# A change to a kernel

A Trainium2 kernel in raw Bass. Each change is traced through the code before it is run; then its result is given, and at the end why.

## The inputs

From the reference program:

~~~python
D_MODEL = 1024
BATCH = 1
SEQ = 512
DEPTH = 2
HEAD_DIM = 64
GM_GROUPS = 4
GM_CHUNK = 128
GM_WIDTH = GM_GROUPS * HEAD_DIM
DA_HEADS = 4
DA_QK_DIM = HEAD_DIM // 2
DA_V_DIM = HEAD_DIM
DA_QK_WIDTH = DA_HEADS * 2 * DA_QK_DIM
DA_WIDTH = DA_HEADS * DA_V_DIM
NSA_HEADS = 8
NSA_KV_GROUPS = 2
NSA_WIDTH = NSA_HEADS * HEAD_DIM
NSA_KV_WIDTH = NSA_KV_GROUPS * HEAD_DIM
CMP_LEN = 32
CMP_STRIDE = 16
CMP_HIDDEN = 256
SLC_LEN = 64
SLC_TOPK = 16
WIN = 512
FORCE_BONUS = 1000.0
Q_BLOCK = 128
SLC_Q_BLOCK = 64
D_FF = 2816
ROPE_THETA = 10000.0
EPS = 1e-6
N_MOD = 9
D_MIX = GM_WIDTH + DA_WIDTH + NSA_WIDTH
IN_WIDTHS = (GM_WIDTH, GM_WIDTH,
             DA_QK_WIDTH, DA_QK_WIDTH, DA_WIDTH,
             NSA_WIDTH, NSA_KV_WIDTH, NSA_KV_WIDTH, NSA_KV_WIDTH,
             NSA_KV_WIDTH, NSA_KV_WIDTH, NSA_KV_WIDTH, 3 * NSA_HEADS)
D_IN = 2 * GM_WIDTH + 2 * DA_QK_WIDTH + DA_WIDTH + NSA_WIDTH + 6 * NSA_KV_WIDTH + 3 * NSA_HEADS
DEPTH_2 = 1
D_MIX_2 = D_MODEL
def setup_inputs(seed=0):
    out = dict(first_inputs(seed))
    for name, value in second_inputs(seed + 1).items():
        if name != "x":
            out[name + "_2"] = value
    return out
def setup_inputs(seed=0):
    import zlib
    import numpy as np
    out = dict(_drawn_inputs(seed))
    spreads = {}
    factors = {'gm_ln_g': 5.217, 'da_lambda': 8.0, 'da_sub_g': 4.984, 'nsa_cmp_pe': 28.253}
    for name, (base, spread) in spreads.items():
        noise = np.random.default_rng([zlib.crc32(name.encode()), seed]).standard_normal(out[name].shape)
        drawn = base * np.exp(spread * noise) if base else spread * noise
        out[name] = __import__('jax').numpy.asarray(drawn.astype(out[name].dtype))
    for name, factor in factors.items():
        out[name] = (out[name] * factor).astype(out[name].dtype)
    return out
~~~

## The kernel

This version passes the check below. Parts that the changes do not touch are left out, as marked.

~~~python
import math
from contextlib import ExitStack
import numpy as np
import concourse.bass as bass
from concourse import mybir
F32 = mybir.dt.float32
U32 = mybir.dt.uint32
F32R = mybir.dt.float32r
BF16 = mybir.dt.bfloat16
ALU = mybir.AluOpType
ACT = mybir.ActivationFunctionType
X = mybir.AxisListType.X
P = 128
D = 1024
S = 512
L = 2
KD = D // P
TT = S // P
FF = 2816
KF = FF // P
HD = 64
NC = (S - 32) // 16 + 1
# ... lines 23 to 35 left out
P_BADA, P_NG, P_LNG, P_BS, P_SUBG, P_LAMV, P_PE, P_ALL = 0, 72, 96, 352, 608, 609, 737, 769
# ... lines 37 to 39 left out
class Chain:
# ... lines 41 to 48 left out
    def wait(self):
        self.eng.wait_ge(self.sem, self.base + self.n)
        if self.passed is not None:
            self.eng.sem_inc(self.passed, 1)
# ... lines 53 to 55 left out
    def leave(self, turns):
        assert self.n == self.per, (self.n, self.per)
        self.base, self.n = 0, self.outer + turns * self.per
def semaphores(nc, ctx, names):
    sems = {}
    for n in names.split():
        n, _, many = n.partition("*")
        own = [ctx.enter_context(nc.semaphore(f"{n}{k}" if many else n)) for k in range(int(many or 1))]
        sems[n] = own if many else own[0]
    return sems
def clear(nc, sems):
    with nc.Block() as block:
        @block.sync
        def _(sp):
            for own in sems.values():
# ... lines 71 to 94 stand in the diff
        with nc.Block() as block:
# ... lines 96 to 117 stand in the diff
                for k in range(KD):
# ... lines 119 to 129 stand in the diff
                    pool.wait_ge(M["w_hi"], n + 1)
                    nc.gpsimd.tensor_tensor(T.wlo[:, n], T.wraw[:, n % 2], T.whi[:, n].bitcast(F32),
                                            ALU.subtract).then_inc(M["w_lo"], 1)
            @block.tensor
            def _(pe):
                pe.wait_ge(M["lc_const"], 16)
                for k in range(KD):
                    pe.wait_ge(M["n_sq"], k + 1)
                    nc.tensor.matmul(psN[:, :], T.const[:, C_ONES:C_ONES + P], sq[:, k % 2], start=k == 0,
                                     stop=k == KD - 1).then_inc(M["n_sum"], 1)
            @block.vector
            def _(dve):
                link = Chain(dve, M["m_ch"])
                link.add(nc.vector.memset(T.eps[:, 0:1], EPS))
# ... lines 144 to 158 stand in the diff
Q_SEMS = "n_sq n_acc n_sum n_root n_rstd "
class Stream:
    def __init__(self, nc, T, M, first):
        self.nc, self.T, self.M, self.first = nc, T, M, first
    def ahead(self, sp=None, act=None, pool=None, pe=None):
        if sp is not None:
            for j in range(2):
                sp.sem_inc(self.M["w_in"][j], 32)
        if act is not None:
            act.sem_inc(self.M["w_hi"], 3)
        if pool is not None:
            pool.sem_inc(self.M["w_lo"], 5)
        if pe is not None:
            pe.sem_inc(self.M["w_mm"], 4)
    def load(self, sp, i, j):
        sp.wait_ge(self.M["w_lo"], i * 4 + j + 1)
        sp.dma_start(self.T.wraw[:, j % 2], self.T.d["wts"][self.first + i * 4 + j]).then_inc(self.M["w_in"][j % 2], 16)
    def landed(self, sp, n):
        sp.wait_ge(self.M["w_in"][n % 2], 16 * (n // 2) + 16)
    def round(self, act, i, j):
        act.wait_ge(self.M["w_in"][j % 2], i * 32 + 16 * (j // 2) + 16)
        act.wait_ge(self.M["w_mm"], i * 4 + j + 1)
        self.nc.scalar.activation(self.T.whi[:, j % 4], self.T.wraw[:, j % 2], ACT.Copy).then_inc(self.M["w_hi"], 1)
    def rest(self, pool, i, j):
        pool.wait_ge(self.M["w_hi"], i * 4 + j + 1)
        self.nc.gpsimd.tensor_tensor(self.T.wlo[:, j % 4], self.T.wraw[:, j % 2], self.T.whi[:, j % 4].bitcast(F32),
                                     ALU.subtract).then_inc(self.M["w_lo"], 1)
    def products(self, j, c, out, xh, xl, first, last):
        w = slice(c * P, (c + 1) * P)
        hi, lo = self.T.whi[:, j % 4, w], self.T.wlo[:, j % 4, w]
# ... lines 189 to 202 stand in the diff
            pe.wait_ge(x_split, k + 1)
            for j in range(2):
                mm = self.products(j, k, out[:, j], xh[:, k], xl[:, k], k == 0, k == KD - 1)
                if k == KD - 1:
                    mm.then_inc(self.M["w_mm"], 1)
class Sums:
    def __init__(self, nc, T, M, acc, sq, ps):
        self.nc, self.T, self.M, self.acc, self.sq, self.ps = nc, T, M, acc, sq, ps
    def square(self, act, o, done):
        act.wait_ge(done, o + 1)
        if o >= 3:
            act.wait_ge(self.M["n_acc"], o - 2)
        out = self.acc if o == 0 else self.sq[:, o % 2]
        self.nc.scalar.activation(out, self.T.xT[:, o], ACT.Square).then_inc(self.M["n_sq"], 1)
    def add(self, pool, o):
        pool.wait_ge(self.M["n_sq"], o + 1)
# ... lines 219 to 221 left out
    def total(self, pe):
        ones = self.T.const[:, C_ONES:C_ONES + P]
        pe.wait_ge(self.M["n_acc"], KD - 2)
        self.nc.tensor.matmul(self.ps, ones, self.acc, start=True, stop=False)
        pe.wait_ge(self.M["n_sq"], KD)
        self.nc.tensor.matmul(self.ps, ones, self.sq[:, (KD - 1) % 2], start=False, stop=True).then_inc(self.M["n_sum"], 1)
    def root(self, act):
        act.wait_ge(self.M["n_sum"], 1)
        self.nc.scalar.activation(self.T.rstd[:, :], self.ps, ACT.Sqrt, bias=self.T.eps[:, 0:1]).then_inc(self.M["n_root"], 1)
    def rstd(self, dve):
        dve.wait_ge(self.M["n_root"], 1)
        self.nc.vector.reciprocal(self.T.rstd[:, :], self.T.rstd[:, :]).then_inc(self.M["n_rstd"], 1)
class Weights:
    def __init__(self, nc, ctx, M, tag, kt, w_of):
        self.nc, self.M, self.kt, self.w_of = nc, M, kt, w_of
        self.raw = ctx.enter_context(nc.sbuf_tensor("wraw" + tag, [P, 4, kt * P], F32))
        self.hi = ctx.enter_context(nc.sbuf_tensor("whi" + tag, [P, 2, kt * P], F32R))
        self.lo = ctx.enter_context(nc.sbuf_tensor("wlo" + tag, [P, 2, kt * P], F32R))
    def load(self, sp, i, j):
        sp.wait_ge(self.M["w_lo"], i * 4 + j + 1)
        sp.dma_start(self.raw[:, j], self.w_of(i, j)).then_inc(self.M["w_in"][j], 16)
    def round(self, act, i, j):
        act.wait_ge(self.M["w_in"][j], i * 16 + 16)
        act.wait_ge(self.M["w_mm"], i * 4 + j + 1)
        self.nc.scalar.activation(self.hi[:, j % 2], self.raw[:, j], ACT.Copy).then_inc(self.M["w_hi"], 1)
    def rest(self, pool, i, j):
        pool.wait_ge(self.M["w_hi"], i * 4 + j + 1)
        self.nc.gpsimd.tensor_tensor(self.lo[:, j % 2], self.raw[:, j], self.hi[:, j % 2].bitcast(F32),
                                     ALU.subtract).then_inc(self.M["w_lo"], 1)
    def first(self, step, eng):
        step(eng, 0, 0)
        step(eng, 0, 1)
    def others(self, step, eng, turns):
        if turns > 1:
            with eng.Fori(0, turns - 1) as i:
# ... lines 257 to 262 left out
    def times(self, pe, i, j, out, xh, xl, k0=0, first=True, last=True, x_split=None):
        pe.wait_ge(self.M["w_lo"], i * 4 + j + 5)
        hi, lo = self.hi[:, j % 2], self.lo[:, j % 2]
        for k in range(self.kt):
            w = slice(k * P, (k + 1) * P)
            if x_split is not None and j == 0:
                pe.wait_ge(x_split, k0 + k + 1)
            self.nc.tensor.matmul(out, hi[:, w], xh[:, k0 + k], start=first and k == 0, stop=False)
            self.nc.tensor.matmul(out, hi[:, w], xl[:, k0 + k], start=False, stop=False)
            mm = self.nc.tensor.matmul(out, lo[:, w], xh[:, k0 + k], start=False, stop=last and k == self.kt - 1)
        mm.then_inc(self.M["w_mm"], 1)
N_SEMS = "n_u n_hi n_lo "
def norm_split(nc, T, M, u, hi, lo, gain, shift, act=None, dve=None):
    slots = u.shape[1]
    for k in range(KD + 1):
        if act is not None and k < KD:
            act.wait_ge(M["n_u"], k + 1)
            nc.scalar.activation(hi[:, k], u[:, k % slots], ACT.Identity, bias=shift[:, k:k + 1]).then_inc(M["n_hi"], 1)
        if dve is not None:
            if k < KD:
                if slots == 2 and k >= 2:
                    dve.wait_ge(M["n_lo"], k - 1)
                nc.vector.scalar_tensor_tensor(u[:, k % slots], T.xT[:, k], gain[:, k:k + 1], T.rstd[:, :],
                                               ALU.mult, ALU.mult).then_inc(M["n_u"], 1)
            if k:
                dve.wait_ge(M["n_hi"], k)
                nc.vector.scalar_tensor_tensor(lo[:, k - 1], u[:, (k - 1) % slots], shift[:, k - 1:k],
                                               hi[:, k - 1].bitcast(F32), ALU.add,
                                               ALU.subtract).then_inc(M["n_lo"], 1)
def split(nc, M, x, hi, lo, act=None, dve=None, W=None):
    for k in range(KD):
        if act is not None:
            if k == 3:
                W.first(W.round, act)
            nc.scalar.activation(hi[:, k], x[:, k], ACT.Copy).then_inc(M["x_hi"], 1)
        if dve is not None:
            dve.wait_ge(M["x_hi"], k + 1)
            nc.vector.tensor_tensor(lo[:, k], x[:, k], hi[:, k].bitcast(F32), ALU.subtract).then_inc(M["x_lo"], 1)
FFN_T, PROJ_T, OUT_T = 2 * KF + 3 * KD, NZ, KD
LAYER_T = 2 * FFN_T + PROJ_T + OUT_T
def ffn(nc, T, layer, which):
    m = 2 * which
    shift, gain = T.mod[:, 24 * m:24 * m + 8], T.gain[:, 8 * m:8 * m + 8]
# ... lines 306 to 323 stand in the diff
        wrow = sb("m_wrow", [P, 3, 2, D])
        prod = sb("m_prod", [P, D])
        ps = ctx.enter_context(nc.psum_tensor("f_ps" + str(which), [P, 4, S], F32))
        psD = ctx.enter_context(nc.psum_tensor("f_psD" + str(which), [P, 2, S], F32))
        psN = ctx.enter_context(nc.psum_tensor("f_psN" + str(which), [P, S], F32))
        W = Stream(nc, T, M, layer * LAYER_T + (FFN_T + PROJ_T + OUT_T if which else 0))
        Q = Sums(nc, T, M, a32[:, 0], sg, psN[:, :])
        norm = (nc, T, M, sg, hh, hl, gain, shift)
        with nc.Block() as block:
# ... lines 333 to 339 stand in the diff
                    sp.dma_start(T.par[:, :], T.d["par"][1 - layer]).then_inc(M["f_par"], 16)
                for n in range(UP, UP + 3):
                    W.load(sp, n // 4, n % 4)
                rows = 0
                for o in range(KD):
                    while rows < dots // 2 and 2 * rows < sum(split[:o + 1]):
# ... lines 346 to 352 stand in the diff
                    for n in range(UP + 3 + 3 * o, min(UP + 6 + 3 * o, FFN_T + 4)):
                        W.load(sp, n // 4, n % 4)
                W.load(sp, (FFN_T + 3) // 4, 3)
                for n in (2, 3):
                    W.landed(sp, FFN_T + n)
            @block.gpsimd
            def _(pool):
                W.ahead(pool=pool)
                with pool.Fori(0, KF // 2) as i:
                    W.rest(pool, i, 3)
                    for j in range(3):
                        W.rest(pool, i + 1, j)
                for o in range(KD):
                    for n in range(UP + 3 + 3 * o, UP + 6 + 3 * o):
                        W.rest(pool, n // 4, n % 4)
# ... lines 368 to 370 left out
            def _(act):
                W.ahead(act=act)
                norm_split(*norm, act=act)
                def silu(i, g):
                    act.wait_ge(M["w_mm"], i * 4 + 2 * g + 5)
                    act.wait_ge(M["f_prod"], i * 2 + g + 1)
                    nc.scalar.activation(sg[:, g], ps[:, 2 * g], ACT.Silu).then_inc(M["f_silu"], 1)
                with act.Fori(0, KF // 2) as i:
# ... lines 379 to 384 left out
                if not which:
                    act.wait_ge(M["f_lam"], 1)
                    nc.scalar.activation(lt[:, 0:2], lt[:, 0:2], ACT.Exp).then_inc(M["f_exp"], 1)
                nc.scalar.activation(lt[:, 3:4], T.eps[:, 0:1], ACT.Sqrt).then_inc(M["f_pre"], 1)
                for o in range(KD):
                    for n in range(UP + 3 + 3 * o, UP + 6 + 3 * o):
                        W.round(act, n // 4, n % 4)
                    Q.square(act, o, M["f_res"])
                Q.root(act)
            @block.tensor
            def _(pe):
                W.ahead(pe=pe)
                W.pair(pe, ps, hh, hl, M["n_lo"])
                for j in (2, 3):
                    W.times(pe, 0, j, ps[:, j], hh, hl)
                with pe.Fori(1, KF // 2) as i:
                    for j in range(4):
                        pe.wait_ge(M["f_prod"], i * 2 + j // 2 + 1)
                        W.times(pe, i, j, ps[:, j], hh, hl)
                for o in range(KD):
                    if o >= 2:
# ... lines 406 to 429 stand in the diff
                        link(nc.vector.tensor_tensor_reduce(prod[:, 0:32], lv[:, 64 * h:64 * h + 32],
                                                            lv[:, 64 * h + 32:64 * h + 64], 1.0, 0.0,
                                                            ALU.mult, ALU.add, lt[:, h:h + 1]))
                    nc.vector.memset(lt[:, 2:3], 0.0).then_inc(M["f_lam"], 1)
                d = 0
                for o in range(KD):
# ... lines 436 to 442 stand in the diff
                        link(nc.vector.tensor_tensor(lt[:, 2:3], lt[:, 0:1], lt[:, 1:2], ALU.subtract))
                        link(nc.vector.tensor_tensor(T.lam[:, 0:1], lt[:, 2:3],
                                                     T.const[:, bass.ds(layer * 2 + C_LAM, 1)], ALU.add))
# ... lines 446 to 456 stand in the diff
                                                   ALU.add).then_inc(M["f_res"], 1)
                Q.rstd(dve)
        clear(nc, M)
def proj(nc, T, layer):
    with ExitStack() as ctx:
        M = semaphores(nc, ctx, N_SEMS + S_SEMS + "n_h p_rope p_wt p_out p_tmm p_tout")
        sb = lambda n, s, t=F32: ctx.enter_context(nc.sbuf_tensor(n, s, t))
        h = sb("p_h", [P, KD, S])
        hh = sb("p_hh", [P, KD, S], F32R)
        hl = sb("p_hl", [P, KD, S], F32R)
        wt = sb("p_wt", [P, KD, NTOK])
        W = Stream(nc, T, M, layer * LAYER_T + FFN_T)
        psZ = ctx.enter_context(nc.psum_tensor("p_psZ", [P, 4, S], F32))
        psT = ctx.enter_context(nc.psum_tensor("p_psT", [P, 2, S], F32))
        chunks = ((0, 512), (512, NTOK - 512))
        shift = T.mod[:, 24:32]
        norm = (nc, T, M, h, hh, hl, T.gain[:, 8:16], shift)
        with nc.Block() as block:
            @block.sync
            def _(sp):
                W.ahead(sp=sp)
                for j in range(4):
                    W.load(sp, 1, j)
                sp.dma_start(wt[:, :, :], T.d["wtok"][layer]).then_inc(M["p_wt"], 16)
                sp.dma_start(T.rope[:, :], T.d["rope"]).then_inc(M["p_rope"], 16)
                for i in range(2, NZ // 4 + 1):
                    for j in range(4):
                        W.load(sp, i, j)
# ... lines 485 to 493 left out
            def _(act):
                W.ahead(act=act)
                norm_split(*norm, act=act)
                for n in range(3, PROJ_T + 3):
                    W.round(act, n // 4, n % 4)
                    if n - 3 < KD:
                        k = n - 3
                        act.wait_ge(M["n_lo"], k + 1)
                        nc.scalar.activation(h[:, k], h[:, k], ACT.Identity, bias=shift[:, k:k + 1]).then_inc(M["n_h"], 1)
            @block.tensor
            def _(pe):
                W.ahead(pe=pe)
                W.pair(pe, psZ, hh, hl, M["n_lo"])
                for n in range(2, PROJ_T):
                    if n >= 4:
                        pe.wait_ge(M["p_out"], n - 3)
                    W.times(pe, n // 4, n % 4, psZ[:, n % 4], hh, hl)
# ... lines 511 to 521 left out
            def _(dve):
                norm_split(*norm, dve=dve)
                for n in range(PROJ_T):
                    dve.wait_ge(M["w_mm"], n + 5)
                    nc.vector.tensor_scalar(T.z[:, n], psZ[:, n % 4], T.const[:, C_SCALE + n:C_SCALE + n + 1], None,
# ... lines 527 to 532 left out
def rope_gate_cmp(nc, T, layer):
    with ExitStack() as ctx:
        M = semaphores(nc, ctx, "r_w r_rot r_rope r_ch r_var r_root r_tri r_vn r_gelu r_v r_sg r_sgo r_sig "
                          "c_pe c_zero c_mm1 c_silu c_tr c_hid c_mm2 c_k c_rot c_fin c_ch")
        sb = lambda n, s: ctx.enter_context(nc.sbuf_tensor(n, s, F32))
# ... lines 538 to 548 left out
        kt = sb("c_kt", [P, 2, NC])
# ... lines 550 to 556 left out
        with nc.Block() as block:
# ... lines 558 to 564 left out
            def _(pool):
                made = 0
                for kv, z in ((0, KC), (1, VC)):
                    for g in range(2):
                        src = T.z[:, z + g, :].rearrange("p (c l two) -> p l c two", two=2, l=8)
                        for par in range(2):
                            rows = slice(64 * par, 64 * par + 64)
                            for lo in range(2):
# ... lines 573 to 575 left out
                                col = P_PE + 16 * kv + 8 * lo
# ... lines 577 to 585 left out
            def _(act):
# ... lines 587 to 591 left out
                nc.scalar.activation(st[:, 1], st[:, 1], ACT.Sqrt).then_inc(M["r_root"], 1)
# ... lines 593 to 643 left out
            def _(dve):
# ... lines 645 to 648 left out
                nc.vector.tensor_copy(T.maskb[:, 0:P], T.const[:, C_IDENT:C_IDENT + P]).then_inc(M["c_zero"], 1)
                nc.vector.tensor_copy(T.maskb[:, P:2 * P], T.const[:, C_MASK:C_MASK + P]).then_inc(M["c_zero"], 1)
# ... lines 651 to 700 left out
                for g in range(2):
                    rows = slice(64 * g, 64 * g + 64)
# ... lines 703 to 714 left out
def soft_attention(nc, T):
# ... lines 716 to 720 left out
    SLOTS = 4
# ... lines 722 to 726 left out
    with ExitStack() as ctx:
        M = semaphores(nc, ctx, "a_s a_nm a_e a_pr a_ch a_t a_te a_pv a_o "
                                "a_cs a_cm a_ce a_cp a_ct a_cte a_gate b_sq b_sum b_root b_wide b_mm b_y")
        sb = lambda n, s: ctx.enter_context(nc.sbuf_tensor(n, s, F32))
# ... lines 731 to 741 left out
        rstd = sb("a_rstd", [P, 16])
# ... lines 743 to 750 left out
        with nc.Block() as block:
# ... lines 752 to 853 left out
            def _(act):
                def exps(g):
# ... lines 856 to 860 left out
                    for h in range(2):
                        nc.scalar.activation(pb[:, g % SLOTS, h, 0:n], psS[:, g % 2, h, 0:n], ACT.Exp,
                                             bias=nm[:, g % SLOTS, h:h + 1], scale=1.0,
# ... lines 864 to 874 left out
                for g in range(G + 2):
# ... lines 876 to 888 left out
                    if t == 0 and u == 6:
                        act.wait_ge(M["b_sum"], 1)
                        nc.scalar.activation(root[:, :], psC[:, SUM0:SUM0 + 16], ACT.Sqrt,
                                             bias=T.eps[:, 0:1]).then_inc(M["b_root"], 1)
            @block.vector
            def _(dve):
# ... lines 895 to 906 left out
                def weigh(g):
# ... lines 908 to 912 left out
                    if da:
                        link(nc.vector.tensor_tensor(rc[:, q, 1:2], rc[:, q, 1:2], T.lam[:, 0:1], ALU.mult))
                        link(nc.vector.tensor_scalar(pb[:, q, 1, 0:n], pb[:, q, 1, 0:n], rc[:, q, 1:2], None, ALU.mult))
                        nc.vector.scalar_tensor_tensor(pb[:, q, 0, 0:n], pb[:, q, 0, 0:n], rc[:, q, 0:1],
                                                       pb[:, q, 1, 0:n], ALU.mult,
                                                       ALU.subtract).then_inc(M["a_pr"], 1)
# ... lines 919 to 924 left out
                def cmp_maxima(t):
# ... lines 926 to 936 left out
                    nc.vector.tensor_tensor(csv, csv, top, ALU.subtract).then_inc(M["a_cm"], 1)
# ... lines 938 to 983 left out
def out_proj(nc, T, at, first, tag):
    with ExitStack() as ctx:
        M = semaphores(nc, ctx, S_SEMS + Q_SEMS + "x_hi x_lo o_res o_pre")
# ... lines 987 to 991 left out
        W = Stream(nc, T, M, at)
        ps = ctx.enter_context(nc.psum_tensor("o_ps" + tag, [P, 4, S], F32))
        psN = ctx.enter_context(nc.psum_tensor("o_psN" + tag, [P, S], F32))
        Q = Sums(nc, T, M, acc[:, :], sq, psN[:, :])
        ends = OUT_T + 3 if first else OUT_T
        with nc.Block() as block:
# ... lines 998 to 1006 left out
            def _(act):
# ... lines 1008 to 1011 left out
                if first:
                    nc.scalar.activation(pre[:, :], T.eps[:, 0:1], ACT.Sqrt).then_inc(M["o_pre"], 1)
# ... lines 1014 to 1042 left out
            def _(dve):
                split(nc, M, T.y, yh, yl, dve=dve)
                for o in range(KD):
                    dve.wait_ge(M["w_mm"], o + 5)
# ... lines 1047 to 1056 left out
def proj2(nc, T):
    with ExitStack() as ctx:
        M = semaphores(nc, ctx, S_SEMS + "x_f x_hi x_lo p_wt p_out p_tmm p_tout")
        sb = lambda n, s, t=F32: ctx.enter_context(nc.sbuf_tensor(n, s, t))
        wt = sb("p2_wt", [P, KD, 256])
        xh = sb("p2_xh", [P, KD, S], F32R)
        xl = sb("p2_xl", [P, KD, S], F32R)
        W = Stream(nc, T, M, L * LAYER_T)
        psZ = ctx.enter_context(nc.psum_tensor("p2_psZ", [P, 4, S], F32))
        psT = ctx.enter_context(nc.psum_tensor("p2_psT", [P, 2, S], F32))
        with nc.Block() as block:
# ... lines 1068 to 1079 left out
            def _(act):
                W.ahead(act=act)
                for k in range(KD):
                    act.wait_ge(M["x_f"], k + 1)
                    nc.scalar.activation(xh[:, k], T.xT[:, k], ACT.Copy).then_inc(M["x_hi"], 1)
# ... lines 1085 to 1108 left out
            def _(dve):
                for k in range(KD + 1):
                    if k < KD:
                        nc.vector.scalar_tensor_tensor(T.xT[:, k], T.xT[:, k], T.q1[:, Q_FG + k:Q_FG + k + 1],
                                                       T.rstd[:, :], ALU.mult, ALU.mult).then_inc(M["x_f"], 1)
                    if k:
                        dve.wait_ge(M["x_hi"], k)
                        nc.vector.tensor_tensor(xl[:, k - 1], T.xT[:, k - 1], xh[:, k - 1].bitcast(F32),
                                                ALU.subtract).then_inc(M["x_lo"], 1)
# ... lines 1118 to 1124 left out
def convs(nc, T):
# ... lines 1126 to 1128 left out
    with ExitStack() as ctx:
        M = semaphores(nc, ctx, "v_w v_sig v_pad v_ch v_conv v_mu v_sq v_var v_root v_cen v_nrm v_pool v_pmm "
                               "v_diag v_u v_dmm v_pc v_cp v_win v_sc")
        sb = lambda n, s: ctx.enter_context(nc.sbuf_tensor(n, s, F32))
# ... lines 1133 to 1135 left out
        rstd = sb("v_rstd", [P, S])
# ... lines 1137 to 1141 left out
        first = sb("v_first", [P, 2, 16])
# ... lines 1143 to 1145 left out
        psD = ctx.enter_context(nc.psum_tensor("v_psD", [P, 2, S], F32))
        psM = ctx.enter_context(nc.psum_tensor("v_psM", [P, 2, S], F32))
        psP = ctx.enter_context(nc.psum_tensor("v_psP", [P, 2, S], F32))
        q1 = T.q1
        with nc.Block() as block:
# ... lines 1151 to 1175 left out
            def _(act):
# ... lines 1177 to 1195 left out
                for a in range(2):
                    nc.scalar.activation(T.y[:, a], h[:, a], ACT.Silu, scale=q1[:, Q_NG + a:Q_NG + a + 1],
                                         bias=q1[:, Q_NB + a:Q_NB + a + 1])
# ... lines 1199 to 1272 left out
def stick_attention(nc, T):
# ... lines 1274 to 1276 left out
    with ExitStack() as ctx:
        M = semaphores(nc, ctx, "k_st k_vst k_s k_z k_abs k_exp k_ln k_ch k_cst k_add k_sp k_sub k_w k_lw "
                               "k_p k_t k_te k_pv k_o")
        sb = lambda n, s: ctx.enter_context(nc.sbuf_tensor(n, s, F32))
# ... lines 1281 to 1295 left out
        with nc.Block() as block:
# ... lines 1297 to 1324 left out
            def _(pe):
# ... lines 1326 to 1328 left out
                with pe.Fori(0, 2) as t:
                    pe.wait_ge(M["k_st"], t * 2 + 2 + 1)
                    for r in range(H):
                        rows = slice(64 * r, 64 * r + 64)
# ... lines 1333 to 1336 left out
                    for r in range(H):
                        rows = slice(64 * r, 64 * r + 64)
# ... lines 1339 to 1358 left out
            def _(act):
# ... lines 1360 to 1362 left out
                with act.Fori(0, 2) as t:
                    for r in range(H):
# ... lines 1365 to 1381 left out
                        for i in range(TT):
                            n = P * (i + 1)
                            act.wait_ge(M["k_exp"], b + i + 1)
                            nc.scalar.activation(e[:, r, i, 0:n], e[:, r, i, 0:n], ACT.Ln,
                                                 bias=1.0).then_inc(M["k_ln"], 1)
                    for r in range(H):
                        b = t * H * TT + r * TT
                        for i in range(TT):
                            n = P * (i + 1)
                            act.wait_ge(M["k_lw"], b + i + 1)
                            nc.scalar.activation(e[:, r, i, 0:n], cum[:, r, i, 0:n], ACT.Exp,
                                                 bias=tot[:, r, i:i + 1]).then_inc(M["k_p"], 1)
# ... lines 1394 to 1441 left out
def layer_norm_features(nc, T):
    with ExitStack() as ctx:
        M = semaphores(nc, ctx, "l_mu l_cen l_sq l_sum l_root l_r l_t l_x")
        sb = lambda n, s: ctx.enter_context(nc.sbuf_tensor(n, s, F32))
        sq = sb("l_sqb", [P, 2, S])
        tmp = sb("l_tmp", [P, 2, S])
        rstd = sb("l_rstd", [P, S])
        ps = ctx.enter_context(nc.psum_tensor("l_ps", [P, 2, S], F32))
        ones = T.const[:, C_ONES:C_ONES + P]
        with nc.Block() as block:
# ... lines 1452 to 1461 left out
            def _(act):
# ... lines 1463 to 1469 left out
                for k in range(KD):
                    act.wait_ge(M["l_t"], k + 1)
                    nc.scalar.activation(T.xT[:, k], tmp[:, k % 2], ACT.Identity,
                                         scale=T.q1[:, Q_L1G + k:Q_L1G + k + 1],
                                         bias=T.q1[:, Q_L1B + k:Q_L1B + k + 1]).then_inc(M["l_x"], 1)
# ... lines 1475 to 1487 left out
def peer_keys(nc, T):
    with ExitStack() as ctx:
        M = semaphores(nc, ctx, W_SEMS + "x_hi x_lo e_keys e_passed e_q e_sc e_top e_ch e_x e_xo")
        sb = lambda n, s, t=F32: ctx.enter_context(nc.sbuf_tensor(n, s, t))
# ... lines 1492 to 1496 left out
        xh = sb("e_xh", [P, KD, S], F32R)
        xl = sb("e_xl", [P, KD, S], F32R)
        W = Weights(nc, ctx, M, "e", KD, lambda i, j: T.d["wq"][i * 4 + j])
# ... lines 1500 to 1516 left out
                pe.sem_inc(M["w_mm"], 2)
# ... lines 1518 to 1636 left out
def peer_experts(nc, T):
    G, SETS = 4, 4
    NG = NSEL // (G * SETS)
    W = G * SETS
    assert NG == PH
    RING = W - 2
    with ExitStack() as ctx:
        M = semaphores(nc, ctx, f"g_idx g_passed g_passed_v g_x g_uv*{W} g_dot g_gelu g_w g_diag "
                                "g_mm g_r g_ln g_al g_ch g_free g_cp g_rt g_out g_fin h_dif h_exp h_pick h_zero")
        sb = lambda n, s, t=F32: ctx.enter_context(nc.sbuf_tensor(n, s, t))
# ... lines 1647 to 1652 left out
        prod = sb("g_prod", [P, D])
# ... lines 1654 to 1794 left out
def build(nc, d):
    T = Tensors()
    T.d = d
    with ExitStack() as ctx:
        sb = lambda n, s: ctx.enter_context(nc.sbuf_tensor(n, s, F32))
        T.const = sb("const", [P, C_ALL])
        T.xT = sb("xT", [P, KD, S])
        T.q1 = sb("q1", [P, Q_ALL])
        T.eps = sb("eps", [P, 2])
        T.zero = sb("zero", [P, P])
        with ExitStack() as cw:
            T.wraw = cw.enter_context(nc.sbuf_tensor("wraw", [P, 2, D], F32))
            T.whi = cw.enter_context(nc.sbuf_tensor("whi", [P, 4, D], F32R))
            T.wlo = cw.enter_context(nc.sbuf_tensor("wlo", [P, 4, D], F32R))
            T.rstd = cw.enter_context(nc.sbuf_tensor("rstd", [P, S], F32))
# ... lines 1810 to 1823 left out
        T.crow = s1("crow", [P, D])
        T.par = s1("par", [P, P_ALL])
        T.mod = s1("mod", [P, 72])
        T.gain = s1("gain", [P, 24])
        T.raw = s1("raw", [P, 72])
        T.lam = s1("lam", [P, 2])
# ... lines 1830 to 1848 left out
    sb = lambda n, s, t=F32: ctx.enter_context(nc.sbuf_tensor(n, s, t))
    T.xtok = sb("xtok", [P, TT, D])
    T.idx = sb("idx", [P, TT * PH + LEAD, TOP], U32)
    T.gates = sb("gates", [P, TT * PH + LEAD, TOP])
    T.topv = sb("topv", [P, 2 * (TT * PH + LEAD), TOP])
    T.topi = sb("topi", [P, 2 * (TT * PH + LEAD), TOP])
# ... lines 1855 to 1898 left out
def layouts(i):
# ... lines 1900 to 1905 left out
    par = np.zeros((L, P, P_ALL), np.float32)
    for l in range(L):
# ... lines 1908 to 1912 left out
        par[l, :, P_SUBG] = np.tile(i["da_sub_g"][l], 2)
# ... lines 1914 to 1939 left out
                stream.append(tiles(i["w_in"][l], zc))
# ... lines 1941 to 1946 left out
def second_layouts(i, a):
    c = np.ascontiguousarray
    r = np.arange
    q1 = np.zeros((P, Q_ALL), np.float32)
# ... lines 1951 to 1977 left out
~~~

## The check

Each version is built for the chip and then run in the instruction-level simulator with its race detector on. The run must end, and the outputs must be finite and agree with the reference within bounds. A version can fail by a data race, a semaphore race, a deadlock, NaN or inf, wrong values, a read of memory that it has not written, or a refusal by the build. The simulator fills memory that was never written with NaN and refuses most reads of bytes that still belong to an earlier tile.

## Change 1, to the kernel above

~~~diff
--- before.py
+++ after.py
@@ -71,24 +71,24 @@
                 for s in own if isinstance(own, list) else [own]:
                     sp.sem_clear(s)
 def modulate(nc, T, link, n):
-    c = slice(24 * n, 24 * n + 24)
-    link(nc.vector.tensor_tensor(T.mod[:, c], T.raw[:, c], T.par[:, P_BADA + 24 * n:P_BADA + 24 * n + 24], ALU.add))
+    c = slice(24 * n, 24 * n + 16)
+    link(nc.vector.tensor_tensor(T.mod[:, c], T.raw[:, c], T.par[:, P_BADA + 24 * n:P_BADA + 24 * n + 16], ALU.add))
     link(nc.vector.scalar_tensor_tensor(T.gain[:, 8 * n:8 * n + 8], T.mod[:, 24 * n + 8:24 * n + 16], 1.0,
                                         T.par[:, P_NG + 8 * n:P_NG + 8 * n + 8], ALU.add, ALU.mult))
+def modulate_gate(nc, T, link, n):
+    c = slice(24 * n + 16, 24 * n + 24)
+    link(nc.vector.tensor_tensor(T.mod[:, c], T.raw[:, c], T.par[:, P_BADA + 24 * n + 16:P_BADA + 24 * n + 24], ALU.add))
     if n != 1:
-        link(nc.vector.tensor_scalar(T.mod[:, 24 * n + 16:24 * n + 24], T.mod[:, 24 * n + 16:24 * n + 24], 0.5, None,
-                                     ALU.mult))
-def mod_dot(nc, T, dve, M, row, prod, col, d):
-    if d:
-        dve.wait_ge(M["m_dot"], d)
-    nc.vector.tensor_tensor_reduce(prod, row, T.crow[:, :], 1.0, 0.0, ALU.mult, ALU.add,
-                                   T.raw[:, col + d:col + d + 1]).then_inc(M["m_dot"], 1)
+        link(nc.vector.tensor_scalar(T.mod[:, c], T.mod[:, c], 0.5, None, ALU.mult))
+def mod_dot(nc, T, dve, M, row, prod, out, d):
+    dve.wait_ge(M["m_dot"], d + 1)
+    nc.vector.tensor_tensor_reduce(prod, row, T.crow[:, :], 1.0, 0.0, ALU.mult, ALU.add, out).then_inc(M["m_dot"], 1)
 def first_modulation(nc, T):
-    RING = 6
+    ROWS = 8
     with ExitStack() as ctx:
-        M = semaphores(nc, ctx, "lc_c lc_silu lc_const lc_x lc_par m_row*6 m_dot m_ch n_sq n_sum n_root n_rstd "
+        M = semaphores(nc, ctx, "lc_c lc_silu lc_const lc_x lc_par m_row*8 m_dot m_ch n_sq n_sum n_root n_rstd "
                                 "w_in*2 w_hi w_lo")
-        wrow = ctx.enter_context(nc.sbuf_tensor("m0_wrow", [P, RING, 2, D], F32))
+        wrow = ctx.enter_context(nc.sbuf_tensor("m0_wrow", [P, ROWS, 2, D], F32))
         prod = ctx.enter_context(nc.sbuf_tensor("m0_prod", [P, D], F32))
         sq = ctx.enter_context(nc.sbuf_tensor("m0_sq", [P, 2, S], F32))
         psN = ctx.enter_context(nc.psum_tensor("m0_psN", [P, S], F32))
@@ -96,22 +96,23 @@
             @block.sync
             def _(sp):
                 sp.dma_start(T.crow[:, :], T.d["c"]).then_inc(M["lc_c"], 16)
-                for j in range(12):
-                    if j >= RING:
-                        sp.wait_ge(M["m_dot"], 2 * (j - RING) + 2)
-                    sp.dma_start(wrow[:, j % RING], T.d["ada"][0, j]).then_inc(M["m_row"][j % RING], 16)
+                for j in range(ROWS):
+                    if j == 2:
+                        sp.dma_start(T.xT[:, :, :], T.d["xT"]).then_inc(M["lc_x"], 16)
+                    if j == 4:
+                        sp.dma_start(T.const[:, :], T.d["const"]).then_inc(M["lc_const"], 16)
+                    if j == 6:
+                        for n in range(2):
+                            sp.dma_start(T.wraw[:, n], T.d["wts"][n]).then_inc(M["w_in"][n], 16)
+                        sp.dma_start(T.par[:, :], T.d["par"][0]).then_inc(M["lc_par"], 16)
+                    sp.dma_start(wrow[:, j], T.d["ada"][0, j]).then_inc(M["m_row"][j], 16)
+                sp.dma_start(T.q1[:, :], T.d["q1"]).then_inc(M["lc_par"], 16)
                 for n in (2, 3):
                     sp.wait_ge(M["w_lo"], n - 1)
                     sp.dma_start(T.wraw[:, n % 2], T.d["wts"][n]).then_inc(M["w_in"][n % 2], 16)
                 sp.wait_ge(M["w_in"][1], 32)
             @block.scalar
             def _(act):
-                nc.scalar.dma_start(T.const[:, :], T.d["const"]).then_inc(M["lc_const"], 16)
-                nc.scalar.dma_start(T.xT[:, :, :], T.d["xT"]).then_inc(M["lc_x"], 16)
-                nc.scalar.dma_start(T.par[:, :], T.d["par"][0]).then_inc(M["lc_par"], 16)
-                nc.scalar.dma_start(T.q1[:, :], T.d["q1"]).then_inc(M["lc_par"], 16)
-                for n in range(2):
-                    nc.scalar.dma_start(T.wraw[:, n], T.d["wts"][n]).then_inc(M["w_in"][n], 16)
                 act.wait_ge(M["lc_c"], 16)
                 nc.scalar.activation(T.crow[:, :], T.crow[:, :], ACT.Silu).then_inc(M["lc_silu"], 1)
                 act.wait_ge(M["lc_x"], 16)
@@ -119,11 +120,12 @@
                     if k >= 2:
                         act.wait_ge(M["n_sum"], k - 1)
                     nc.scalar.activation(sq[:, k % 2], T.xT[:, k], ACT.Square).then_inc(M["n_sq"], 1)
+                act.wait_ge(M["n_sum"], KD)
+                act.wait_ge(M["m_ch"], 3)
+                nc.scalar.activation(T.rstd[:, :], psN[:, :], ACT.Sqrt, bias=T.eps[:, 0:1]).then_inc(M["n_root"], 1)
                 for n in range(3):
                     act.wait_ge(M["w_in"][n % 2], 16 * (n // 2) + 16)
                     nc.scalar.activation(T.whi[:, n], T.wraw[:, n % 2], ACT.Copy).then_inc(M["w_hi"], 1)
-                act.wait_ge(M["n_sum"], KD)
-                nc.scalar.activation(T.rstd[:, :], psN[:, :], ACT.Sqrt, bias=T.eps[:, 0:1]).then_inc(M["n_root"], 1)
             @block.gpsimd
             def _(pool):
                 for n in range(3):
@@ -144,15 +146,17 @@
                 link.add(nc.vector.memset(T.eps[:, 1:2], LN_EPS))
                 link(nc.vector.memset(T.zero[:, :], 0.0))
                 dve.wait_ge(M["lc_silu"], 1)
-                for d in range(24):
+                dve.sem_inc(M["m_dot"], 1)
+                for d in range(2 * ROWS):
                     j = d // 2
-                    dve.wait_ge(M["m_row"][j % RING], 16 * (j // RING) + 16)
-                    mod_dot(nc, T, dve, M, wrow[:, j % RING, d % 2], prod[:, :], 0, d)
-                dve.wait_ge(M["m_dot"], 24)
+                    if d == 2 * ROWS - 2:
+                        dve.wait_ge(M["n_root"], 1)
+                        nc.vector.reciprocal(T.rstd[:, :], T.rstd[:, :]).then_inc(M["n_rstd"], 1)
+                    dve.wait_ge(M["m_row"][j], 16)
+                    mod_dot(nc, T, dve, M, wrow[:, j, d % 2], prod[:, :], T.raw[:, d:d + 1], d)
+                dve.wait_ge(M["m_dot"], 2 * ROWS + 1)
                 dve.wait_ge(M["lc_par"], 32)
                 modulate(nc, T, link, 0)
-                dve.wait_ge(M["n_root"], 1)
-                nc.vector.reciprocal(T.rstd[:, :], T.rstd[:, :]).then_inc(M["n_rstd"], 1)
         clear(nc, M)
 W_SEMS = "w_in*4 w_hi w_lo w_mm "
 S_SEMS = "w_in*2 w_hi w_lo w_mm "
@@ -189,14 +193,16 @@
         self.nc.tensor.matmul(out, hi, xh, start=first, stop=False)
         self.nc.tensor.matmul(out, hi, xl, start=False, stop=False)
         return self.nc.tensor.matmul(out, lo, xh, start=False, stop=last)
-    def times(self, pe, i, j, out, xh, xl, k0=0, kt=KD, first=True, last=True, x_split=None):
+    def slices(self, pe, i, j, out, xh, xl, k0, kt, first, last, x_split):
         pe.wait_ge(self.M["w_lo"], i * 4 + j + 3)
         for c in range(kt):
             k = k0 + c
             if x_split is not None:
                 pe.wait_ge(x_split, k + 1)
-            mm = self.products(j, c, out, xh[:, k], xl[:, k], first and c == 0, last and c == kt - 1)
+            mm = self.products(j, c, out, xh[k], xl[k], first and c == 0, last and c == kt - 1)
         mm.then_inc(self.M["w_mm"], 1)
+    def times(self, pe, i, j, out, xh, xl):
+        self.slices(pe, i, j, out, [xh[:, k] for k in range(KD)], [xl[:, k] for k in range(KD)], 0, KD, True, True, None)
     def pair(self, pe, out, xh, xl, x_split):
         pe.wait_ge(self.M["w_lo"], 4)
         for k in range(KD):
@@ -306,18 +312,29 @@
     gate = T.mod[:, 48 * which + 16:48 * which + 24]
     UP = 2 * KF
     PIECES = ((0, 8), (8, 7), (15, 7))
-    col0, dots = (0, 24) if which else (24, 48)
+    EARLY = 0 if which else 7
+    col0, dots = (0, 16) if which else (16 + 4 * EARLY, 56 - 4 * EARLY)
     mod_layer = 1 - layer if which else layer
-    split = (4, 4, 4, 4, 4, 4, 0, 0) if which else (7, 7, 7, 7, 7, 7, 6, 0)
+    split = (3, 3, 3, 3, 2, 2, 0, 0) if which else (4, 4, 4, 4, 4, 4, 4, 0)
+    KL = 16
     with ExitStack() as ctx:
         M = semaphores(nc, ctx, N_SEMS + S_SEMS + Q_SEMS + "f_silu f_prod f_ahi f_act f_res f_par f_ch f_lam f_exp f_pre "
-                                                           "m_row*3 m_dot")
+                                                           "m_row*3 m_early*2 m_dot m_raw")
         sb = lambda n, s, t=F32: ctx.enter_context(nc.sbuf_tensor(n + str(which), s, t))
-        ah = sb("f_ah", [P, KF, S], F32R)
-        al = sb("f_al", [P, KF, S], F32R)
+        ah = sb("f_ah", [P, KL, S], F32R)
+        al = sb("f_al", [P, KL, S], F32R)
+        with ExitStack() as c2:
+            ahe = c2.enter_context(nc.sbuf_tensor("f_ahe" + str(which), [P, KF - KL, S], F32R))
+            ale = c2.enter_context(nc.sbuf_tensor("f_ale" + str(which), [P, KF - KL, S], F32R))
+        with ExitStack() as c2:
+            erow = c2.enter_context(nc.sbuf_tensor("m_erow" + str(which), [P, 2, 2, D], F32))
+            eprod = c2.enter_context(nc.sbuf_tensor("m_eprod" + str(which), [P, D], F32))
+        c3 = ctx.enter_context(ExitStack())
+        c3.enter_context(nc.sbuf_tensor("f_hold" + str(which), [P, 2 * (KF - KL), S], F32R))
         sg = sb("f_sg", [P, 2, S])
         a32 = sb("f_a32", [P, 2, S])
         lt = sb("f_lt", [P, 4])
+        some = sb("m_some", [P, 4])
         with ExitStack() as c2:
             hh = c2.enter_context(nc.sbuf_tensor("f_hh" + str(which), [P, KD, S], F32R))
             hl = c2.enter_context(nc.sbuf_tensor("f_hl" + str(which), [P, KD, S], F32R))
@@ -333,7 +350,16 @@
             @block.sync
             def _(sp):
                 W.ahead(sp=sp)
-                with sp.Fori(1, KF // 2) as i:
+                if EARLY:
+                    for g in range(2):
+                        sp.dma_start(erow[:, g], T.d["ada"][mod_layer, 8 + g]).then_inc(M["m_early"][g], 16)
+                    with sp.Fori(1, EARLY) as i:
+                        for j in range(4):
+                            W.load(sp, i, j)
+                        for g in range(2):
+                            sp.wait_ge(M["m_dot"], i * 4 + 2 * g - 1)
+                            sp.dma_start(erow[:, g], T.d["ada"][mod_layer, i * 2 + 8 + g]).then_inc(M["m_early"][g], 16)
+                with sp.Fori(max(EARLY, 1), KF // 2) as i:
                     for j in range(4):
                         W.load(sp, i, j)
                 if which:
@@ -346,7 +372,7 @@
                         if rows < 3:
                             sp.wait_ge(M["w_mm"], UP + 4)
                         else:
-                            sp.wait_ge(M["m_dot"], 2 * (rows - 3) + 2)
+                            sp.wait_ge(M["m_dot"], 4 * EARLY + 2 * (rows - 3) + 3)
                         sp.dma_start(wrow[:, rows % 3], T.d["ada"][mod_layer, col0 // 2 + rows]
                                      ).then_inc(M["m_row"][rows % 3], 16)
                         rows += 1
@@ -406,24 +432,44 @@
                         pe.wait_ge(M["f_res"], o - 1)
                     for c, (k0, kt) in enumerate(PIECES):
                         n = UP + 3 * o + c
-                        W.times(pe, n // 4, n % 4, psD[:, o % 2], ah, al, k0=k0, kt=kt, first=c == 0, last=c == 2,
-                                x_split=M["f_act"] if o == 0 else None)
+                        hi = [ah[:, k] if k < KL else ahe[:, k - KL] for k in range(KF)]
+                        lo = [al[:, k] if k < KL else ale[:, k - KL] for k in range(KF)]
+                        W.slices(pe, n // 4, n % 4, psD[:, o % 2], hi, lo, k0, kt, c == 0, c == 2,
+                                 M["f_act"] if o == 0 else None)
                 Q.total(pe)
             @block.vector
             def _(dve):
                 dve.sem_inc(M["f_prod"], 2)
                 norm_split(*norm, dve=dve)
-                with dve.Fori(0, KF // 2) as i:
+                dve.sem_inc(M["m_dot"], 1)
+                def gated(i, g, hi, lo):
+                    dve.wait_ge(M["f_silu"], i * 2 + g + 1)
+                    dve.wait_ge(M["w_mm"], i * 4 + 2 * g + 6)
+                    nc.vector.tensor_tensor(a32[:, g], sg[:, g], ps[:, 2 * g + 1], ALU.mult).then_inc(M["f_prod"], 1)
+                    dve.wait_ge(M["f_prod"], i * 2 + g + 3)
+                    nc.vector.tensor_copy(hi, a32[:, g]).then_inc(M["f_ahi"], 1)
+                    dve.wait_ge(M["f_ahi"], i * 2 + g + 1)
+                    nc.vector.tensor_tensor(lo, a32[:, g], hi.bitcast(F32), ALU.subtract).then_inc(M["f_act"], 1)
+                if EARLY:
+                    with dve.Fori(0, EARLY) as i:
+                        for g in range(2):
+                            gated(i, g, ah[:, i * 2 + g], al[:, i * 2 + g])
+                            dve.wait_ge(M["m_early"][g], i * 16 + 16)
+                            for h in range(2):
+                                mod_dot(nc, T, dve, M, erow[:, g, h], eprod[:, :], some[:, 2 * g + h:2 * g + h + 1],
+                                        i * 4 + 2 * g + h)
+                        dve.wait_ge(M["m_dot"], i * 4 + 5)
+                        nc.vector.tensor_copy(T.raw[:, bass.ds(i * 4 + 16, 4)], some[:, :]).then_inc(M["m_raw"], 1)
+                        dve.wait_ge(M["m_raw"], i + 1)
+                with dve.Fori(EARLY, KL // 2) as i:
                     for g in range(2):
-                        dve.wait_ge(M["f_silu"], i * 2 + g + 1)
-                        dve.wait_ge(M["w_mm"], i * 4 + 2 * g + 6)
-                        nc.vector.tensor_tensor(a32[:, g], sg[:, g], ps[:, 2 * g + 1], ALU.mult).then_inc(M["f_prod"], 1)
-                        dve.wait_ge(M["f_prod"], i * 2 + g + 3)
-                        nc.vector.tensor_copy(ah[:, i * 2 + g], a32[:, g]).then_inc(M["f_ahi"], 1)
-                        dve.wait_ge(M["f_ahi"], i * 2 + g + 1)
-                        nc.vector.tensor_tensor(al[:, i * 2 + g], a32[:, g], ah[:, i * 2 + g].bitcast(F32),
-                                                ALU.subtract).then_inc(M["f_act"], 1)
+                        gated(i, g, ah[:, i * 2 + g], al[:, i * 2 + g])
+                with dve.Fori(KL // 2, KF // 2) as i:
+                    for g in range(2):
+                        gated(i, g, ahe[:, i * 2 + g - KL], ale[:, i * 2 + g - KL])
                 link = Chain(dve, M["f_ch"])
+                if not which:
+                    modulate_gate(nc, T, link, 0)
                 if not which:
                     lv = T.par[:, P_LAMV:P_LAMV + 128]
                     for h in range(2):
@@ -436,7 +482,8 @@
                     for _ in range(split[o]):
                         j = d // 2
                         dve.wait_ge(M["m_row"][j % 3], 16 * (j // 3) + 16)
-                        mod_dot(nc, T, dve, M, wrow[:, j % 3, d % 2], prod[:, :], col0, d)
+                        mod_dot(nc, T, dve, M, wrow[:, j % 3, d % 2], prod[:, :], T.raw[:, col0 + d:col0 + d + 1],
+                                4 * EARLY + d)
                         d += 1
                     if o == 2 and not which:
                         dve.wait_ge(M["f_exp"], 1)
@@ -446,11 +493,13 @@
                         link(nc.vector.tensor_tensor(T.lam[:, 1:2], T.par[:, P_SUBG:P_SUBG + 1],
                                                      T.const[:, bass.ds(layer * 2 + C_LAM + 1, 1)], ALU.mult))
                     if o == KD - 1:
-                        dve.wait_ge(M["m_dot"], dots)
+                        dve.wait_ge(M["m_dot"], 4 * EARLY + dots + 1)
                         if which:
                             dve.wait_ge(M["f_par"], 16)
                         for n in (0,) if which else (1, 2):
                             modulate(nc, T, link, n)
+                            if n:
+                                modulate_gate(nc, T, link, n)
                     dve.wait_ge(M["w_mm"], UP + 3 * o + 7)
                     x = T.xT[:, o]
                     nc.vector.scalar_tensor_tensor(x, psD[:, o % 2], gate[:, o:o + 1], x, ALU.mult,
~~~

### Trace

1. Hunks in order.
- `modulate` now covers 16 columns per group. `modulate_gate` covers columns 16..23 (`T.mod`, `T.raw`, `T.par`).
- `mod_dot` takes an explicit `out` and waits `m_dot >= d + 1`.
- `first_modulation`: `wrow` goes from 6 to 8 slots, 16 dots, semaphores `m_row*8`. All loads move to SP, the Sqrt moves before the weight rounding, and the reciprocal moves to d = 14.
- `Stream.times` is split into `slices`, which takes lists, and a plain `times`.
- `ffn` constants: `EARLY`, `col0`, `dots`, `split`, `KL = 16`. Semaphores `m_early*2` and `m_raw` are added.
- `ffn` buffers: `ah`/`al` shrink to 16 slices; `ahe`/`ale`, `erow`/`eprod` and `f_hold` overlay each other; `some` is new.
- SP gets an early loop. DVE gets three loops in place of one, plus gate modulation.
- PE reads `ah` or `ahe` by slice. `m_dot` thresholds are shifted.

2. Column coverage. First block: d = 0..15, rows 0..7, `T.raw[:, d:d + 1]` gives columns 0..15. `modulate(..., 0)` reads exactly those 16. In ffn 0, SP loads rows 8, 9, then `i * 2 + 8 + g` for i = 1..6, ending at 21. DVE copies `some` to `bass.ds(i * 4 + 16, 4)`: i = 0 gives 16..19, i = 3 gives 28..31, i = 6 gives 40..43. Main part: `col0` = 16 + 28 = 44 and `dots` = 28, so columns 44..71 from rows 22..35; split sums to 7 × 4 = 28. ffn 1: 16 dots, split 3+3+3+3+2+2 = 16, columns 0..15. Every column has one writer, from the right row.

3. Who writes the gate before it is read? ffn 0 reads `T.mod[:, 16:24]` in the residual. `modulate_gate(nc, T, link, 0)` stands before the o loop when `not which`, and its raw columns 16..23 come from i = 0 and 1. In `modulate`, the second instruction reads the first one's output with nothing but `link` between them. `Chain.__call__` is among lines left out, but that established use makes the link the wait. The factor 0.5 still applies for n = 0 and 2. ffn 1 reads `mod` 64..71, made by n = 2 in ffn 0 through the `if n:` branch. Group 1's gate (40..47) is made there too, without 0.5.

4. Does the gate see the right `T.par`? ffn 1 loads `par[1 - layer]` and waits `f_par`; the next ffn 0 reads it. ffn 1 itself calls only `modulate` for n = 0, and the lambda reads are under `not which`. Layer 0 uses `par[0]`, gated by `lc_par >= 32`, which requires both par and q1 in full.

5. First block, ACT. Sqrt reads `eps`. `m_ch` gets 3 increments: two `link.add` memsets and the `link` on zero. `act.wait_ge(M["m_ch"], 3)` therefore covers eps; later increments of `m_ch` come only from `modulate`, after the chain's own wait at 3. Is there a cycle with DVE at d = 14, which waits `n_root`? ACT needs `lc_c`, `lc_x`, `n_sum`, `m_ch`; PE needs `lc_const` and `n_sq`. None needs a dot. SP issues every load before its first wait (`w_lo`), so no cycle exists.

6. First block, DMA semaphores. `m_row[j]` is used once each. `w_in[0]` gets tile 0, then tile 2 after `w_lo >= 1`, which follows ACT's wait at 16. `w_in[1]` behaves likewise and ends at 32, on which SP waits. `w_in[0]` at 32 is waited by ACT at n = 2. This respects the Trainium skill's DMA page: only the full count means the data landed, and two in-flight DMAs do not share a semaphore with a partial wait.

7. The reciprocal is no longer last on DVE. It reads `rstd` after `n_root`; neighbouring dots touch `prod`, `raw`, `wrow`. No instruction in this block reads `rstd` afterwards. `m_dot` runs from 1 to 17, and the wait `2 * ROWS + 1` = 17 closes the raw writes before `modulate`.

8. ffn `m_dot` arithmetic. After `sem_inc` it is 1, and dot d leaves d + 2. SP at i = 1, g = 0 waits 3: dots 0 and 1 read `erow[:, 0]`. At g = 1 it waits 5: dots 2 and 3. At i = 4, g = 0 it waits 15: dots 12, 13 belong to i = 3. At i = 6, g = 1 it waits 25: dots 22, 23. Each reload follows both readers. `m_early[g]` reaches 16i + 16, and its next DMA is issued only after dots that waited on the former one. Main part in ffn 0: rows = 3 waits 28 + 3 = 31, where dots 28, 29 leave 31. The last wait is 28 + 28 + 1 = 57, and dot 55 leaves 57. In ffn 1 rows = 3 waits 3 and the end is 17. All exact.

9. `some` reuse. The copy waits `m_dot >= i * 4 + 5` (5 at i = 0, 29 at i = 6), and `m_raw >= i + 1` holds back the next writes and, at the end, the gate reads. `eprod` is written serially through `mod_dot`'s wait.

10. Can SP's new waits starve the weights? At i = 1, SP loads tiles 4..7 first. The last load needs `w_lo >= 8`, i.e. tile 5 rested; its rounding needs `w_mm >= 6`, tile 1 multiplied. Then SP waits for the dots of i = 0, which need tiles 0..3 and rows already issued. In general the loads of trip i need products up to tile 4i - 3, whose `f_prod` wait reaches `gated(i - 2, 0)`; the dots waited on need tiles up to 4i - 1, already loaded. The ACT loop's middle lines are left out but unchanged. No cycle appears. The second loop starts at `max(EARLY, 1)` = 7, or 1 in ffn 1, so trips 1..10 are all covered.

11. Overlay. `ah` and `al` take 32768 bytes each. `ahe` and `ale` take 12288 each, 24576 together. `erow` is 16384 and `eprod` 4096, 20480 together, inside the same 24576. `f_hold` is 12 × 2048 = 24576, so `sg` and the rest start beyond it. 65536 + 24576 = 90112 equals the former 2 × 45056. Growth is `some`, 16 bytes plus any padding. Reading a handle after its stack closes is also how `hh`/`hl` are used. First-block `wrow` at 64 KiB plus `prod` and `sq` is 72 KiB, below the ffn's own scratch.

12. Does anything of `erow`/`eprod` outlive the first `ahe` write? The DVE wait at 29 completes every early dot, and each dot followed its DMA's full `m_early` count. The last early DMA pair is i = 6, consumed by the dots at i = 6. DVE writes `ahe` only in `Fori(KL // 2, KF // 2)`, i = 8..10, after that. Indices `i * 2 + g - KL`: 0, 1 at i = 8; 2, 3 at i = 9; 4, 5 at i = 10. `ah` gets 0..13, then 14, 15 at i = 7 in ffn 0; in ffn 1 it gets 0..15 from trips 0..7.

13. PE. `slices` at o = 0 waits `f_act >= k + 1` for k = 0..21; every `gated` adds one in slice order, 22 in all. At k = 16 it reads `ahe[:, 0]`, written at i = 8, g = 0, which leaves `f_act` at 17. Start and stop flags stay at the first and last piece, so the accumulation group in each `psD` bank is unchanged. `times` loses keywords; printed `Stream` callers pass none, while `out_proj`'s PE lines are left out.

14. Operands. New dots and copies are fp32 in SBUF on DVE at partition 0. No new engine touches PSUM, and `gated` keeps its `w_mm` and `f_silu` waits. Semaphores grow by three in `ffn` and by two in `first_modulation`, under the 256 on the core, of which some are reserved.

15. Forecast. No fault was met. The riskiest access is the `ahe`/`ale` write over `erow`/`eprod`; it is closed by `dve.wait_ge(M["m_dot"], i * 4 + 5)` at i = 6, following the `m_early` waits. Residual doubt lies in the unseen `times` callers and in dynamic index expressions. The change is expected to pass.

Verdict before the run: it passes the check (chance of passing: 88 in 100).

### Result

The version passed the check. It also gave the right result on a Trainium2 chip.

## Why change 1 passed

A near version failed with a data race:

~~~text
RaceCondition: Single-core race (core 0)
READ(eps) without proper synchronization with prior op WRITE(eps) which is DVE instruction #1, but this READ is only synchronized with DVE instructions through #0.
Prior Instruction I-128 : DVE Memset out=[dt.float32@eps_set:[[2, 128], [1, 1]]] mode=Const constant=897988541  update:S[m_ch]++1
Current Instruction I-92 : ACT Activation wait:S[n_sum]>=8 out=[dt.float32@rstd_set:[[512, 128], [1, 512]]] in=[dt.float32@m0_psN_set:[[512, 128], [1, 512]], dt.float32@eps_set:[[2, 128], [1, 1]], 1, 0] func=ActivationFunctionType.Sqrt  update:S[n_root]++1
~~~

From that version to this one:

~~~diff
--- before.py
+++ after.py
@@ -122,4 +122,5 @@
                     nc.scalar.activation(sq[:, k % 2], T.xT[:, k], ACT.Square).then_inc(M["n_sq"], 1)
                 act.wait_ge(M["n_sum"], KD)
+                act.wait_ge(M["m_ch"], 3)
                 nc.scalar.activation(T.rstd[:, :], psN[:, :], ACT.Sqrt, bias=T.eps[:, 0:1]).then_inc(M["n_root"], 1)
                 for n in range(3):
~~~

The easiest place to break is the moved Sqrt in `first_modulation`. It reads `bias=T.eps[:, 0:1]`, which DVE writes with `memset(T.eps[:, 0:1], EPS)`. The near version has only `act.wait_ge(M["n_sum"], KD)` before it. `n_sum` comes from PE, whose own waits are on `lc_const` and `n_sq`; nothing in that chain comes from DVE.

The message names this pair: I-128, the DVE Memset that updates `m_ch` (DVE instruction #1), and I-92, the ACT Sqrt waiting `n_sum>=8`, synchronized with DVE only through #0.

This version adds `act.wait_ge(M["m_ch"], 3)`. The first three `m_ch` increments are the memsets of `T.eps[:, 0:1]`, `T.eps[:, 1:2]` and `T.zero`, each attached to its instruction, so 3 covers the eps write. The rule, an ordered cross-engine read after write, comes from the message. None of those memsets waits on the Sqrt, so no cycle arises.

The kernel before the change had the same Sqrt later, after the three weight roundings, with no direct wait on DVE. It was ordered indirectly: the third rounding waited for `w_in[0]` at 32, and SP issued that load only after its ring waits on `m_dot`, up to 12, which DVE reaches after the memsets. The change moved the Sqrt before the roundings and removed the ring waits, so that path was gone.

The trace in hindsight. Step 5 decided it: it asks whether the Sqrt's `eps` is written, counts three `m_ch` increments, closes it with the added wait and rules out a cycle. One sentence of step 5 is too wide: SP issues the loads of weight tiles 2 and 3 after its `w_lo` waits, not before. The Sqrt needs neither tile, so the finding of no cycle stands. The recounts agree: `m_dot` 29 after dot 27, 57 and 17 at the ends, 90112 bytes on both sides.

Steps 3 and 5 leaned on the left-out `Chain.__call__`, and step 13 left `out_proj`'s PE lines open; the passing run settles these for the simulator, and the given chip result agrees for that run. Step 15 ranked the buffer overlay as the riskiest access, while the near run shows the eps read was the place where one missing line fails.

To carry over. When an activation is moved earlier on its queue, check that every operand, a small bias tile included, has a wait reaching its writer on another engine, not just the main input.
